# A change to a kernel

A Trainium2 kernel in raw Bass. Each change is traced through the code before it is run; then its result is given, and at the end why.

## The inputs

From the reference program:

~~~python
D_MODEL = 1024
BATCH = 1
SEQ = 256
DEPTH = 2
CHUNK = 64
D_MIX = D_MODEL
HEAD_DIM = 64
LRU_WIDTH = D_MIX // 4
LRU_BLOCKS = 4
LRU_BLOCK_W = LRU_WIDTH // LRU_BLOCKS
LRU_CONV = 4
LRU_C = 8.0
SWA_HEADS = (D_MIX // 4) // HEAD_DIM
SWA_KV_HEADS = 2
SWA_GROUP = SWA_HEADS // SWA_KV_HEADS
SWA_WINDOW = 128
SWA_WIN_CHUNKS = SWA_WINDOW // CHUNK
DIFF_HEADS = (D_MIX // 2) // (2 * HEAD_DIM)
DIFF_VDIM = 2 * HEAD_DIM
Q_BLOCK = 128
REL_BUCKETS = 32
REL_MAX_DIST = 128
N_BIAS_HEADS = SWA_HEADS + DIFF_HEADS
D_FF = 2816
EPS = 1e-6
NEG_INF = -1e30
IN_SPLITS = (
    LRU_WIDTH,
    LRU_WIDTH,
    SWA_HEADS * HEAD_DIM,
    SWA_KV_HEADS * HEAD_DIM,
    SWA_KV_HEADS * HEAD_DIM,
    DIFF_HEADS * 2 * HEAD_DIM,
    DIFF_HEADS * 2 * HEAD_DIM,
    DIFF_HEADS * DIFF_VDIM,
)
D_IN = sum(IN_SPLITS)
IN_OFFSETS = tuple(int(v) for v in np.cumsum(IN_SPLITS)[:-1])
kernel_name = 'hybrid_parallel_heads_streaming_encoder'
~~~

The reference program's inputs, by name, type and shape:

~~~text
x: float32 [1, 256, 1024]
rel_bias: float32 [32, 8]
ffn1_norm_pre: float32 [2, 1024]
ffn1_norm_post: float32 [2, 1024]
ffn1_w_gate: float32 [2, 1024, 2816]
ffn1_w_up: float32 [2, 1024, 2816]
ffn1_w_down: float32 [2, 2816, 1024]
mix_norm_pre: float32 [2, 1024]
mix_norm_post: float32 [2, 1024]
w_in: float32 [2, 1024, 2560]
w_out: float32 [2, 1024, 1024]
lru_conv_w: float32 [2, 4, 256]
lru_conv_b: float32 [2, 256]
lru_w_a: float32 [2, 4, 64, 64]
lru_b_a: float32 [2, 256]
lru_w_x: float32 [2, 4, 64, 64]
lru_b_x: float32 [2, 256]
lru_lambda: float32 [2, 256]
swa_sinks: float32 [2, 4]
diff_lambda_q1: float32 [2, 64]
diff_lambda_k1: float32 [2, 64]
diff_lambda_q2: float32 [2, 64]
diff_lambda_k2: float32 [2, 64]
diff_head_gain: float32 [2, 4, 128]
ffn2_norm_pre: float32 [2, 1024]
ffn2_norm_post: float32 [2, 1024]
ffn2_w_gate: float32 [2, 1024, 2816]
ffn2_w_up: float32 [2, 1024, 2816]
ffn2_w_down: float32 [2, 2816, 1024]
~~~

## The kernel

This version passes the check below. Parts that the changes do not touch are left out, as marked.

~~~python
import math
from contextlib import ExitStack
import numpy as np
import concourse.bass as bass
from concourse import mybir
F32 = mybir.dt.float32
F32R = mybir.dt.float32r
I32 = mybir.dt.int32
ALU = mybir.AluOpType
ACT = mybir.ActivationFunctionType
AX = mybir.AxisListType.X
P = 128
L, S, D, FF = 2, 256, 1024, 2816
NT = S // P
KT = D // P
PAIRS = FF // (2 * P)
UC = 2 * P
HD = 64
HALF = D // 2
EPS = 1e-6
SCALE = HD ** -0.5
NEG = -1e30
RING = 5
LAG = 2
FFN_ORDER = []
# ... lines 26 to 29 left out
TAIL = tuple(range(PAIRS - 1 - LAG, PAIRS))
FFN_ORDER += [("down", pair_) for pair_ in TAIL]
FFN_UNITS = len(FFN_ORDER)
assert FFN_UNITS == 3 * PAIRS
LRU_X, LRU_G, SWQ, SWKV, DQ, DK, DV = "lru_x", "lru_g", "swq", "swkv", "dq", "dk", "dv"
COLUMN = {LRU_X: 0, LRU_G: 256, SWQ: 512, SWKV: 768, DQ: 1024, DK: 1536, DV: 2048}
IN_ORDER = ((DV, 0), (DV, 1), (DQ, 0), (DK, 0), (DQ, 1), (DK, 1), (LRU_X, 0), (SWQ, 0), (SWKV, 0), (LRU_G, 0))
IN_UNITS = len(IN_ORDER)
U_DQ0, U_DK0, U_DQ1, U_DK1, U_LRU_X, U_SWQ, U_SWKV, U_LRU_G = range(2, 10)
OUT_KT = (4, 6, 0, 2)
OUT_A, OUT_B, OUT_LRU, OUT_SWA = range(4)
OUT_UNITS = len(OUT_KT)
MIX_UNITS = IN_UNITS + OUT_UNITS
LAYER_UNITS = 2 * FFN_UNITS + MIX_UNITS
ALL_UNITS = L * LAYER_UNITS
STAGES = 3 * L
JOBS = 3
JOB_A, JOB_B, JOB_SWA = 0, 1, 2
JOB_KT = (4, 6, 2)
SHIFTS = 384
PC_CONV = 0
PC_CB, PC_BA, PC_BX, PC_LAM = 8, 10, 12, 14
PC_N = 16
N_PARAMS = 4 + 2 + 4 + 4 + 3
POOL_LINKS = 8
GELU_C = math.sqrt(2.0 / math.pi)
POST, PRE = 0, 1
def stage_unit(s, n):
    l, part = divmod(s, 3)
    return l * LAYER_UNITS + (0, FFN_UNITS, FFN_UNITS + MIX_UNITS)[part] + n
def ffn_unit(s, kind, pair):
    return stage_unit(s, FFN_ORDER.index((kind, pair)))
def last_unit(s):
    return stage_unit(s, (MIX_UNITS if s % 3 == 1 else FFN_UNITS) - 1)
def ffn_number(s):
    return 2 * (s // 3) + (1 if s % 3 == 2 else 0)
def pair_number(s, i):
    return ffn_number(s) * (PAIRS - 1) + i - 1
def hid_number(s, i):
    return ffn_number(s) * PAIRS + i
def apart_number(l, u, t):
    within = 2 * (u - U_DQ0) + t if u <= U_SWKV else 2 * (U_SWKV - U_DQ0) + 1 + t
    return l * (2 * (IN_UNITS - 2) - 1) + within
def quarter(s, t, h):
    return 4 * s + 2 * t + h
def root_number(s, t, kind):
    if s == 0:
        return t
    return 4 * s - 2 + (t if s == STAGES else 2 * t + kind)
class Chain:
    def __init__(self, eng, sem):
        self.eng, self.sem, self.n = eng, sem, 0
    def link(self, ins):
        self.n += 1
        ins.then_inc(self.sem, 1)
        self.eng.wait_ge(self.sem, self.n)
def program(nc, a, consts, out):
    ctx = ExitStack()
    with ctx:
        def sb(name, shape, dt=F32):
            return ctx.enter_context(nc.sbuf_tensor(name, shape, dt))
        def sem(name):
            return ctx.enter_context(nc.semaphore(name))
        ring_base = (nc.sbuf_base + 31) // 32 * 32
        raw = sb("raw", [P, RING, 2048])
        wlo = nc.alloc_sbuf_tensor_at("wlo", [P, RING, 2048], F32R, offset=ring_base)
        whi = sb("whi", [P, RING, 2048], F32R)
# ... lines 97 to 127 left out
        pool_tmp = sb("pool_tmp", [P, 2, S])
        onehot, vec, table = prob[0:32, 0:SHIFTS], prob[0:8, 512:512 + SHIFTS], prob[0:32, 1000:1008]
        tile_small = up_small
        ss = sb("ss", [P, 2, 2, 2])
# ... lines 132 to 137 left out
        nw = sb("nw", [P, 4, 4])
        sm = sb("sm", [P, 16, 8])
        UP = ctx.enter_context(nc.psum_tensor("UP", [P, 2048], F32))
        Y = ctx.enter_context(nc.psum_tensor("Y", [P, 2048], F32))
        shifts = nc.dram_tensor("shift_rows", [8, SHIFTS], F32, kind="Internal").ap()
        scratch = nc.dram_tensor("shift_scratch", [8, P, SHIFTS], F32, kind="Internal").ap()
        x_loaded = [sem(f"x_loaded{t}") for t in range(NT)]
        consts_loaded, ident_loaded = sem("consts_loaded"), sem("ident_loaded")
        vec_done, vec_copied, vec_stored, vec_spread, shifted_loaded = (
            sem(n) for n in ("vec_done", "vec_copied", "vec_stored", "vec_spread", "shifted_loaded"))
        bias_ready = sem("bias_ready")
        raw_loaded = [sem(f"raw_loaded{i}") for i in range(RING)]
        hi_ready, lo_ready, unit_used = sem("hi_ready"), sem("lo_ready"), sem("unit_used")
        pre_loaded, post_loaded, params_loaded = sem("pre_loaded"), sem("post_loaded"), sem("params_loaded")
        y_banks, y_squared, y_weighed = sem("y_banks"), sem("y_squared"), sem("y_weighed")
        x_half, x_squared = sem("x_half"), sem("x_squared")
        root_base, root_ready = sem("root_base"), sem("root_ready")
        xs_ready, xs_turned, xT_hi, xT_lo = sem("xs_ready"), sem("xs_turned"), sem("xT_hi"), sem("xT_lo")
        tok_first, tok_tanh, tok_hid, tok_turned = (sem(n) for n in ("tok_first", "tok_tanh", "tok_hid", "tok_turned"))
        gate_low, up_low = sem("gate_low"), sem("up_low")
        gate_sum, up_sum = sem("gate_sum"), sem("up_sum")
        gate_tanh, swished = sem("gate_tanh"), sem("swished")
        hid_ready, hid_hi, hid_lo = sem("hid_ready"), sem("hid_hi"), sem("hid_lo")
        first_tile, tile_low, tile_sum, tile_copied = (sem(n) for n in ("first_tile", "tile_low", "tile_sum", "tile_copied"))
        scores_done, logits_ready = sem("scores_done"), sem("logits_ready")
# ... lines 163 to 167 left out
        conv_ready, gates_done, gates_tanh = sem("conv_ready"), sem("gates_done"), sem("gates_tanh")
        decay_tanh, decay_sqrt = sem("decay_tanh"), sem("decay_sqrt")
        g_squared, g_cubed, g_tanh, lru_ready = sem("g_squared"), sem("g_cubed"), sem("g_tanh"), sem("lru_ready")
        dve_order, pool_order, out_done = sem("dve_order"), sem("pool_order"), sem("out_done")
        pad_zero, eps_set = sem("pad_zero"), sem("eps_set")
        block = ctx.enter_context(nc.Block())
        def cols(k, w):
            return w[:, k % RING, :].rearrange("p (k n) -> p k n", k=KT)
        def rows(k, w):
            return w[:, k % RING, :].rearrange("p (k n) -> p k n", k=2)
        def bank(ps, b, lo=0, hi=512):
            return ps[:, 512 * b + lo:512 * b + hi]
        def feature_half(h):
            return slice(HALF * h, HALF * h + HALF)
        def hidden(i):
            r = i % 4
            return yT[:, 2 * r:2 * r + 2, :, :]
        def wait_y_bank(eng, s, b):
            if b < 2 * NT - 1:
                eng.wait_ge(y_banks, s * (2 * NT - 1) + b + 1)
            else:
                eng.wait_ge(unit_used, last_unit(s) + 1)
        def wait_tile_read(eng, l, u, t):
            eng.wait_ge(tile_sum, apart_number(l, u, t) + 1)
        def wait_values_copied(eng, l, n):
            eng.wait_ge(tile_copied, 5 * l + n)
# ... lines 194 to 197 left out
        def maps_hi(t):
            return t[:, 0:1024].rearrange("p (m s) -> p m s", m=4)
        def maps_lo(t):
            return t[:, 1024:1536].rearrange("p (m s) -> p m s", m=4)
        SCORE_BANKS = (bank(Y, 0), bank(Y, 1), bank(Y, 2), bank(Y, 3))
        TURN_HI = (bank(UP, 2), bank(UP, 2), UP[:, 0:1024])
        TURN_LO = (bank(UP, 3), bank(UP, 3), bank(UP, 2))
        VALUES = (bank(UP, 2), bank(UP, 2), bank(UP, 0))
        OUT_TURNED = (bank(UP, 3), bank(UP, 1), bank(UP, 3))
        GATES = (bank(UP, 3), bank(UP, 0))
        @block.sync
        def _(sp):
            def row(t, l):
                return t[l:l + 1, :].rearrange("a n -> (a n)").partition_broadcast(P)
            def load(k, dst, src):
                if k >= RING:
                    sp.wait_ge(unit_used, k - RING + 1)
                sp.dma_start(dst, src).then_inc(raw_loaded[k % RING], 16)
            def load_cols(k, w, l, col):
                load(k, cols(k, raw), w[l].rearrange("(k p) n -> p k n", p=P)[:, :, col:col + UC])
            def load_rows(k, w, l, kt):
                load(k, rows(k, raw), w[l, kt * P:(kt + 2) * P, :].rearrange("(k p) n -> p k n", p=P))
            def load_pre(s):
                if s:
                    sp.wait_ge(xs_ready, quarter(s - 1, 1, 1) + 1)
                l, part = divmod(s, 3)
                sp.dma_start(gains[:, 0, :], row(a[("ffn1_norm_pre", "mix_norm_pre", "ffn2_norm_pre")[part]], l)).then_inc(pre_loaded, 16)
            def load_post(s):
                if s:
                    sp.wait_ge(y_weighed, 4 * s)
                l, part = divmod(s, 3)
                sp.dma_start(gains[:, 1, :], row(a[("ffn1_norm_post", "mix_norm_post", "ffn2_norm_post")[part]], l)).then_inc(post_loaded, 16)
            def ffn(s, first=0):
                l, part = divmod(s, 3)
                wg, wu, wd = (a[("ffn1_w_" if part == 0 else "ffn2_w_") + n] for n in ("gate", "up", "down"))
                for n, (kind, i) in enumerate(FFN_ORDER):
                    k = stage_unit(s, n)
                    if n >= first:
                        if kind == "down":
                            load_rows(k, wd, l, 2 * i)
                        else:
                            load_cols(k, wg if kind == "gate" else wu, l, i * UC)
                    if n == 9:
                        load_post(s)
                    if n == 12 and s + 1 < STAGES:
                        load_pre(s + 1)
            def mixer(s):
                l = s // 3
                for u, (kind, part) in enumerate(IN_ORDER):
                    load_cols(stage_unit(s, u), a["w_in"], l, COLUMN[kind] + UC * part)
                    if u == 7:
                        load_post(s)
                    if u == 8:
                        load_pre(s + 1)
                for n, kt in enumerate(OUT_KT):
                    load_rows(stage_unit(s, IN_UNITS + n), a["w_out"], l, kt)
            sp.dma_start(x[:, 0, :], a["x"][0, 0:P, :]).then_inc(x_loaded[0], 16)
            sp.dma_start(ident[:, :], consts["ident"][:, :]).then_inc(ident_loaded, 16)
            load_pre(0)
            load_cols(0, a["ffn1_w_gate"], 0, 0)
            sp.dma_start(x[:, 1, :], a["x"][0, P:2 * P, :]).then_inc(x_loaded[1], 16)
            for s in range(STAGES):
                if s % 3 == 1:
                    mixer(s)
                else:
                    ffn(s, 1 if s == 0 else 0)
            for t in range(NT):
                for h in range(2):
                    sp.wait_ge(x_half, quarter(STAGES - 1, t, h) + 1)
                    sp.dma_start(out[0, t * P:(t + 1) * P, feature_half(h)], x[:, t, feature_half(h)]).then_inc(out_done, 16)
            sp.wait_ge(out_done, 16 * 2 * NT)
        @block.gpsimd
        def _(pool):
            G = nc.gpsimd
            def row(t, l):
                return t[l:l + 1, :].rearrange("a n -> (a n)").partition_broadcast(P)
            def small_parameters(l):
                if l:
                    pool.wait_ge(x_half, quarter(3 * l - 2, 1, 1) + 1)
                pool.wait_ge(pad_zero, 1)
                for i, name in enumerate(("lru_conv_b", "lru_b_a", "lru_b_x", "lru_lambda")):
                    pool.dma_start(par[:, PC_CB + 2 * i:PC_CB + 2 * i + 2].unsqueeze(2),
                                   a[name].rearrange("l (t p) -> l p t", p=P)[l:l + 1].rearrange("a p t -> p t a"),
                                   allow_slow_non_contiguous=True).then_inc(params_loaded, 16)
                for t in range(2):
                    pool.dma_start(par[:, PC_CONV + 4 * t:PC_CONV + 4 * t + 4].unsqueeze(2),
                                   a["lru_conv_w"][l:l + 1, :, t * P:(t + 1) * P].rearrange("a j p -> p j a"),
                                   allow_slow_non_contiguous=True).then_inc(params_loaded, 16)
                for i, name in enumerate(("lru_w_a", "lru_w_x")):
                    for h in range(2):
# ... lines 288 to 293 left out
                pool.dma_start(laminit[:, :], row(consts["laminit"], l)).then_inc(params_loaded, 16)
            pool.dma_start(onehot[:, :], consts["onehot"][:, :]).then_inc(consts_loaded, 16)
            pool.dma_start(table[:, :], a["rel_bias"][:, :]).then_inc(consts_loaded, 16)
            pool.wait_ge(vec_copied, 1)
            pool.dma_start(shifts[:, :], vec[:, :]).then_inc(vec_stored, 16)
            pool.wait_ge(hi_ready, 8)
            small_parameters(0)
            pool.wait_ge(hi_ready, 12)
            pool.wait_ge(vec_stored, 16)
            pool.dma_start(scratch[:, :, :], shifts[:, :].unsqueeze(1).to_broadcast([8, P, SHIFTS])).then_inc(vec_spread, 16)
            pool.wait_ge(vec_spread, 16)
            pool.dma_start(bias[:, :, :], bass.AP(scratch.tensor, P - 1, [[SHIFTS - 1, P], [P * SHIFTS, 8], [1, S]]))\
# ... lines 306 to 317 left out
                def per_tile(c, step=1):
                    return par[:, c:c + step + 1:step].unsqueeze(2).to_broadcast([P, 2, S])
# ... lines 320 to 328 left out
        def _(pe):
            def unit_ready(k):
                pe.wait_ge(hi_ready, k + 1)
                pe.wait_ge(lo_ready, k + 1)
            def keep_clock(n):
                for _ in range(n):
                    nc.tensor.matmul(bank(UP, 3, 0, P), ident[:, :], ident[:, :], start=True, stop=True)
            def feature_tile(dst, k, c):
                h, o = cols(k, whi), cols(k, wlo)
                for kt in range(KT):
                    nc.tensor.matmul(dst[:, 0:2 * S], h[:, kt, c:c + P], xT[:, kt, :, :].rearrange("p h s -> p (h s)"),
                                     start=kt == 0, stop=False, skip_group_check=True)
                    mm = nc.tensor.matmul(dst[:, S:2 * S], o[:, kt, c:c + P], xT[:, kt, 0, :],
                                          start=False, stop=kt == KT - 1, skip_group_check=True)
                return mm
            def token_rows(k, parts, t, b, first, last):
                h, o = rows(k, whi), rows(k, wlo)
                for n, (act_hi, act_lo) in enumerate(parts):
                    for stat, mov, start, stop in ((act_hi, h, first and n == 0, False), (act_hi, o, False, False),
                                                   (act_lo, h, False, last and n == len(parts) - 1)):
                        mm = nc.tensor.matmul(bank(Y, 2 * t + b), stat[:, t * P:(t + 1) * P],
                                              mov[:, n, 512 * b:512 * b + 512], start=start, stop=stop)
                return mm
            def both_banks(k, parts, t, first=False):
                h, o = rows(k, whi), rows(k, wlo)
                for n, (act_hi, act_lo) in enumerate(parts):
                    for stat, mov, start in ((act_hi, h, first and n == 0), (act_hi, o, False), (act_lo, h, False)):
                        for b in range(2):
                            mm = nc.tensor.matmul(bank(Y, 2 * t + b), stat[:, t * P:(t + 1) * P],
                                                  mov[:, n, 512 * b:512 * b + 512], start=start, stop=False)
                return mm
            def turn(s, t, h):
                pe.wait_ge(xs_ready, quarter(s, t, h) + 1)
                for kt in range(4 * h, 4 * h + 4):
                    tr = nc.tensor.transpose(UP[:, 1024 * t + P * kt:1024 * t + P * kt + P],
                                             xs[:, t, kt * P:(kt + 1) * P], ident[:, :])
                tr.then_inc(xs_turned, 1)
            def token_units(s, t, first_signal):
                units = stage_unit(s, 0), stage_unit(s, 1)
                tok = slice(t * P, t * P + P)
                for n, k in enumerate(units):
                    unit_ready(k)
                    for kt in range(KT):
                        if n == 0 and kt % 4 == 0:
                            pe.wait_ge(xT_hi, quarter(s, t, kt // 4) + 1)
                        dst = bank(Y, 2 * t + n, 0, UC)
                        nc.tensor.matmul(dst, xT[:, kt, 0, tok], cols(k, whi)[:, kt, :], start=kt == 0, stop=False)
                        nc.tensor.matmul(dst, xT[:, kt, 0, tok], cols(k, wlo)[:, kt, :], start=False, stop=False)
                for n, k in enumerate(units):
                    for kt in range(KT):
                        if n == 0 and kt % 4 == 0:
                            pe.wait_ge(xT_lo, quarter(s, t, kt // 4) + 1)
                        mm = nc.tensor.matmul(bank(Y, 2 * t + n, 0, UC), xT[:, kt, 1, tok], cols(k, whi)[:, kt, :],
                                              start=False, stop=kt == KT - 1)
                    mm.then_inc(unit_used if t else first_signal, 1)
            def enter(s, first_signal, turned_parts):
                for h in range(turned_parts, 2):
                    turn(s, 0, h)
                token_units(s, 0, first_signal)
                if s:
                    pe.wait_ge(x_half, quarter(s - 1, 1, 0) + 1)
                    keep_clock(3)
                    pe.wait_ge(x_squared, quarter(s, 1, 1) + 1)
                    keep_clock(3)
                for h in range(2):
                    turn(s, 1, h)
                token_units(s, 1, first_signal)
            def ffn(s):
                f = ffn_number(s)
                def hidden_parts(i):
                    return [(hidden(i)[:, n, 0, :], hidden(i)[:, n, 1, :]) for n in range(2)]
                def hidden_ready(i):
                    pe.wait_ge(hid_lo, hid_number(s, i) + 1)
                def gate_unit(i):
                    k = ffn_unit(s, "gate", i)
                    if i > 1:
                        pe.wait_ge(gate_sum, pair_number(s, i - 1) + 1)
                    unit_ready(k)
                    feature_tile(bank(UP, 0), k, 0)
                    feature_tile(bank(UP, 1), k, P).then_inc(unit_used, 1)
                def up_unit(i):
                    k = ffn_unit(s, "up", i)
                    if i > 1:
                        pe.wait_ge(up_sum, pair_number(s, i - 1) + 1)
                    unit_ready(k)
                    feature_tile(bank(UP, 2), k, 0)
                    feature_tile(bank(UP, 3), k, P).then_inc(unit_used, 1)
                def turn_first_pair():
                    for t in range(NT):
                        pe.wait_ge(tok_hid, 2 * f + t + 1)
                        for c in range(2):
                            tr = nc.tensor.transpose(bank(Y, 0, S * c + P * t, S * c + P * t + P),
                                                     hid[:, t, c * P:(c + 1) * P], ident[:, :])
                    tr.then_inc(tok_turned, 1)
                pe.wait_ge(xT_lo, quarter(s, 1, 1) + 1)
                gate_unit(1)
                turn_first_pair()
                up_unit(1)
                for i in range(2, PAIRS):
                    gate_unit(i)
                    up_unit(i)
                    if i < PAIRS - 1:
                        k = ffn_unit(s, "down", i - LAG)
                        unit_ready(k)
                        hidden_ready(i - LAG)
                        both_banks(k, hidden_parts(i - LAG), 0, i == LAG)
                        both_banks(k, hidden_parts(i - LAG), 1, i == LAG).then_inc(unit_used, 1)
                for i in TAIL:
                    k = ffn_unit(s, "down", i)
                    unit_ready(k)
                    hidden_ready(i)
                    if i < TAIL[-1]:
                        both_banks(k, hidden_parts(i), 0)
                    else:
                        for b in range(2):
                            token_rows(k, hidden_parts(i), 0, b, False, True).then_inc(y_banks, 1)
                for i in TAIL:
                    k = ffn_unit(s, "down", i)
                    if i < TAIL[-1]:
                        both_banks(k, hidden_parts(i), 1).then_inc(unit_used, 1)
                    else:
                        token_rows(k, hidden_parts(i), 1, 0, False, True).then_inc(y_banks, 1)
                        if s + 1 < STAGES:
                            turn(s + 1, 0, 0)
                        token_rows(k, hidden_parts(i), 1, 1, False, True).then_inc(unit_used, 1)
            def scores(l, j):
                u = {JOB_A: U_DK0, JOB_B: U_DK1, JOB_SWA: U_SWKV}[j]
# ... lines 456 to 472 left out
            def turned_weights(j):
                return logit if j == JOB_SWA else prob
# ... lines 475 to 504 left out
            def turn_output(l, j):
                pe.wait_ge(att_ready, l * JOBS + j + 1)
                for t in range(NT):
                    for f in range(2):
                        tr = nc.tensor.transpose(OUT_TURNED[j][:, (2 * f + t) * P:(2 * f + t) * P + P], att[:, 2 * t + f, :],
                                                 ident[:, :])
                tr.then_inc(attT_done, 1)
# ... lines 512 to 520 left out
            def mixer(s):
# ... lines 522 to 542 left out
                def out_unit(n):
                    return stage_unit(s, IN_UNITS + n)
                def mixed(n):
                    kt = OUT_KT[n]
                    return [(yT[:, kt + i, 0, :], yT[:, kt + i, 1, :]) for i in range(2)]
                def out_ready(n, order):
                    unit_ready(out_unit(n))
                    pe.wait_ge(mix_lo, l * OUT_UNITS + order)
# ... lines 551 to 579 left out
                out_ready(OUT_A, 1)
                both_banks(out_unit(OUT_A), mixed(OUT_A), 0, True)
                wait_tile_read(pe, l, U_LRU_G, 1)
                turn_output(l, JOB_B)
                both_banks(out_unit(OUT_A), mixed(OUT_A), 1, True).then_inc(unit_used, 1)
                out_ready(OUT_B, 2)
                pe.wait_ge(gates_tanh, 2 * l + 2)
# ... lines 587 to 589 left out
                both_banks(out_unit(OUT_B), mixed(OUT_B), 1).then_inc(unit_used, 1)
                turn_output(l, JOB_SWA)
                out_ready(OUT_LRU, 3)
                both_banks(out_unit(OUT_LRU), mixed(OUT_LRU), 0)
                out_ready(OUT_SWA, 4)
                for b in range(2):
                    token_rows(out_unit(OUT_SWA), mixed(OUT_SWA), 0, b, False, True).then_inc(y_banks, 1)
                both_banks(out_unit(OUT_LRU), mixed(OUT_LRU), 1).then_inc(unit_used, 1)
                token_rows(out_unit(OUT_SWA), mixed(OUT_SWA), 1, 0, False, True).then_inc(y_banks, 1)
                token_rows(out_unit(OUT_SWA), mixed(OUT_SWA), 1, 1, False, True).then_inc(unit_used, 1)
                turn(s + 1, 0, 0)
            pe.wait_ge(ident_loaded, 16)
            keep_clock(6)
            pe.wait_ge(consts_loaded, 32)
            nc.tensor.matmul(UP[0:8, 0:SHIFTS], table[:, :], onehot[:, :], start=True, stop=True).then_inc(vec_done, 1)
            pe.wait_ge(vec_copied, 1)
            for s in range(STAGES):
                enter(s, first_tile if s % 3 == 1 else tok_first, 1 if s else 0)
                if s % 3 == 1:
                    mixer(s)
                else:
                    ffn(s)
        @block.scalar
        def _(act):
            A = nc.scalar
            def split(k):
                if k >= ALL_UNITS:
                    return
                act.wait_ge(raw_loaded[k % RING], (k // RING + 1) * 16)
                if k >= RING:
                    act.wait_ge(unit_used, k - RING + 1)
                A.activation(whi[:, k % RING, :], raw[:, k % RING, :], ACT.Copy).then_inc(hi_ready, 1)
            def square_y(s, t, b):
                wait_y_bank(act, s - 1, 2 * t + b)
                A.activation(junk[:, feature_half(b)], bank(Y, 2 * t + b), ACT.Square,
                             accum_out=ss[:, t, POST, b:b + 1]).then_inc(y_squared, 1)
            def square_x(s, t, h):
                if s:
                    act.wait_ge(x_half, quarter(s - 1, t, h) + 1)
                else:
                    act.wait_ge(x_loaded[t], 16)
                A.activation(junk[:, feature_half(h)], x[:, t, feature_half(h)], ACT.Square,
                             accum_out=ss[:, t, PRE, h:h + 1]).then_inc(x_squared, 1)
            def norm_root(s, t, kind):
                factor = 1.0 if kind == PRE or (s - 1) % 3 == 1 else 0.5
                if kind == POST:
                    act.wait_ge(y_squared, quarter(s - 1, t, 1) + 1)
                else:
                    act.wait_ge(x_squared, quarter(s, t, 1) + 1)
                act.wait_ge(root_base, root_number(s, t, kind) + 1)
                A.activation(root[:, t, kind:kind + 1], ss[:, t, kind, 1:2], ACT.Sqrt, scale=1.0 / (D * factor * factor),
                             bias=base_sum[:, t, kind:kind + 1]).then_inc(root_ready, 1)
            def turned_hi(s, t, h):
                act.wait_ge(xs_turned, quarter(s, t, h) + 1)
                A.activation(xT[:, 4 * h:4 * h + 4, 0, t * P:t * P + P],
                             bank(UP, 2 * t + h).rearrange("p (k s) -> p k s", k=4), ACT.Copy).then_inc(xT_hi, 1)
            def load_root_table():
                act.wait_ge(eps_set, 1)
                A.activation(nw[:, 3, 3:4], epsb[:, :], ACT.Sqrt)
            def enter(s, splits):
                for t in range(NT):
                    if s:
                        square_y(s, t, 0)
                        if t:
                            turned_hi(s, 0, 1)
                        square_y(s, t, 1)
                        norm_root(s, t, POST)
                        if t == 0:
                            for k in splits:
                                split(k)
                    for h in range(2):
                        square_x(s, t, h)
                    norm_root(s, t, PRE)
                    if s == 0 and t == 1:
                        split(1)
                    for h in range(2):
                        if not (s and t == 0 and h == 1):
                            turned_hi(s, t, h)
                    if s == 0 and t == 0:
                        split(0)
            def ffn(s):
                f = ffn_number(s)
                def hidden_hi(i):
                    act.wait_ge(hid_ready, pair_number(s, i) + 1)
                    if i >= 4:
                        act.wait_ge(unit_used, ffn_unit(s, "down", i - 4) + 1)
                    A.activation(hidden(i)[:, :, 0, :], hid[:, :, :], ACT.Copy).then_inc(hid_hi, 1)
                def token_tanh(t):
                    if t == 0:
                        act.wait_ge(tok_first, 2 * f + 1)
                    else:
                        act.wait_ge(unit_used, ffn_unit(s, "gate", 0) + 1)
                    A.activation(tanh[:, t, :], bank(Y, 2 * t, 0, UC), ACT.Tanh, scale=0.5).then_inc(tok_tanh, 1)
                def first_hidden_hi():
                    act.wait_ge(tok_turned, f + 1)
                    A.activation(hidden(0)[:, :, 0, :], bank(Y, 0).rearrange("p (c s) -> p c s", c=2), ACT.Copy).then_inc(hid_hi, 1)
                def gate_parts(i, lead):
                    act.wait_ge(unit_used, ffn_unit(s, "gate", i) + 1)
                    A.activation(gate_small[:, :, :], UP[:, 0:1024].rearrange("p (f c) -> p f c", f=2)[:, :, S:2 * S],
                                 ACT.Copy).then_inc(gate_low, 1)
                    lead()
                    act.wait_ge(gate_sum, pair_number(s, i) + 1)
                    if i == 1:
                        act.wait_ge(tok_hid, 2 * f + 2)
                    A.activation(tanh[:, :, :], gate[:, :, :], ACT.Tanh, scale=0.5).then_inc(gate_tanh, 1)
                def up_parts(i):
                    act.wait_ge(unit_used, ffn_unit(s, "up", i) + 1)
                    A.activation(up_small[:, :, :], UP[:, 1024:2048].rearrange("p (f c) -> p f c", f=2)[:, :, S:2 * S],
                                 ACT.Copy).then_inc(up_low, 1)
                split(stage_unit(s, 2))
                token_tanh(0)
                split(stage_unit(s, 3))
                token_tanh(1)
                split(stage_unit(s, 4))
                split(stage_unit(s, 5))
                for i in range(1, PAIRS):
                    ahead = 4 if i < PAIRS - 1 else 3
                    gate_parts(i, lambda: split(ffn_unit(s, "gate", i) + 4))
                    if i == 1:
                        first_hidden_hi()
                    up_parts(i)
                    split(ffn_unit(s, "up", i) + 4)
                    hidden_hi(i)
                    if LAG <= i < PAIRS - 1:
                        split(ffn_unit(s, "down", i - LAG) + 4)
                    if s % 3 == 0 and i == 3:
                        small_parameters(s // 3)
                load_root_table()
            def mixer(s):
                l = s // 3
                def values_copy(u, t):
                    if t == 0:
                        act.wait_ge(first_tile, l * IN_UNITS + u + 1)
                    else:
                        act.wait_ge(unit_used, stage_unit(s, u) + 1)
                    A.activation(dv[:, t, S * u:S * u + S], bank(Y, 2 * t + u, 0, UC), ACT.Copy).then_inc(tile_copied, 1)
                def tile(u, t):
                    if t:
                        act.wait_ge(unit_used, stage_unit(s, u) + 1)
                    else:
                        act.wait_ge(first_tile, l * IN_UNITS + u + 1)
                    if u == U_SWKV and t == 1:
                        A.activation(swv[:, :, :].rearrange("p t n -> p (t n)"), bank(UP, 1, 0, S), ACT.Copy).then_inc(tile_copied, 1)
                        return
                    n = apart_number(l, u, t)
                    if n > 1:
                        act.wait_ge(tile_sum, n - 1)
                    A.activation(tile_small[:, n % 2, :], bank(UP, t, S, 2 * S), ACT.Copy).then_inc(tile_low, 1)
                def exps(j, between):
                    act.wait_ge(logits_ready, l * JOBS + j + 1)
# ... lines 740 to 749 left out
                def copy_turned(j):
                    act.wait_ge(turned, l * JOBS + j + 1)
                    n, probT = (4, logit) if j == JOB_SWA else (2, prob)
                    A.activation(probT[:, 0:2 * n * P], TURN_HI[j][:, 0:2 * n * P], ACT.Copy)
                    A.activation(probT[:, 1024:1024 + n * P], TURN_LO[j][:, 0:n * P], ACT.Copy).then_inc(turned_copied, 1)
                def square_output(j):
                    act.wait_ge(att_done, l * JOBS + j + 1)
                    A.activation(junk[:, 0:512], VALUES[j], ACT.Square).then_inc(att_squared, 1)
                def output_hi(j):
                    act.wait_ge(attT_done, l * JOBS + j + 1)
                    kt = JOB_KT[j]
                    A.activation(yT[:, kt:kt + 2, 0, :], OUT_TURNED[j].rearrange("p (f s) -> p f s", f=2), ACT.Copy).then_inc(mix_hi, 1)
                def gate_tanhs(g):
                    act.wait_ge(gates_done, 2 * l + g + 1)
                    act.wait_ge(sp_ready, l + 1)
                    for t in range(2):
                        th = A.activation(lru_tanh[:, g, t, :], GATES[g][:, S * t:S * t + S], ACT.Tanh,
                                          scale=0.5, bias=sm[:, 14, 2 * g + t:2 * g + t + 1])
                    th.then_inc(gates_tanh, 1)
# ... lines 769 to 776 left out
                def sp(n):
                    split(stage_unit(s, n))
# ... lines 779 to 827 left out
                act.wait_ge(lru_ready, l + 1)
                A.activation(yT[:, 0:2, 0, :], lru_out[:, :, :], ACT.Copy).then_inc(mix_hi, 1)
                output_hi(JOB_SWA)
                sp(15)
            def small_parameters(l):
                act.wait_ge(sp_abs, l + 1)
                A.activation(sm[:, 8, 0:2], sm[:, 7, 0:2], ACT.Exp, scale=-1.0)
                A.activation(sm[:, 0, 4:6], sm[:, 0, 0:2], ACT.Exp).then_inc(sp_exp, 1)
            load_root_table()
            for s in range(STAGES):
                enter(s, [stage_unit(s, 1)] if s and s % 3 != 2 else [])
                if s % 3 == 1:
                    mixer(s)
                else:
                    ffn(s)
            for t in range(NT):
                for b in range(2):
                    square_y(STAGES, t, b)
                norm_root(STAGES, t, POST)
        @block.vector
        def _(dve):
            chain = Chain(dve, dve_order)
            link = chain.link
            V = nc.vector
            def split(k):
                if k >= ALL_UNITS:
                    return
                dve.wait_ge(hi_ready, k + 1)
                V.tensor_tensor(wlo[:, k % RING, :], raw[:, k % RING, :], whi[:, k % RING, :].bitcast(F32),
                                ALU.subtract).then_inc(lo_ready, 1)
            def rsqrt4(y, sums, scale, eps):
                v, half, w, t = (nw[:, i, 0:4] for i in range(4))
                def times_squared(factor):
                    link(V.tensor_tensor(w, y, y, ALU.mult))
                    link(V.tensor_tensor(w, w, factor, ALU.mult))
                link(V.tensor_scalar(v, sums, scale, eps, ALU.mult, ALU.add))
                V.tensor_scalar(half, v, -0.5, None, ALU.mult)
                link(V.tensor_scalar(y.bitcast(I32), v.bitcast(I32), -0.5, 1597463007.0, ALU.mult, ALU.add))
                times_squared(v)
                link(V.tensor_scalar(t, w, 0.375, -1.25, ALU.mult, ALU.add))
                link(V.tensor_tensor(t, t, w, ALU.mult))
                link(V.scalar_tensor_tensor(y, t, 1.875, y, ALU.add, ALU.mult))
                times_squared(half)
                link(V.scalar_tensor_tensor(y, w, 1.5, y, ALU.add, ALU.mult))
            def norm_base(s, t, kind):
                factor = 1.0 if kind == PRE or (s - 1) % 3 == 1 else 0.5
                scale, eps = 1.0 / (D * factor * factor), EPS / (factor * factor)
                if kind == POST:
# ... lines 876 to 880 left out
            def norm_scale(s, t, kind):
                factor = 1.0 if kind == PRE or (s - 1) % 3 == 1 else 0.5
                y, w, half = rs[:, t, kind:kind + 1], rw[:, t, kind:kind + 1], half_sum[:, t, kind, 1:2]
                if kind == POST:
# ... lines 885 to 892 left out
            def weigh_y(s, t, b):
                dve.wait_ge(post_loaded, 16 * s)
                dve.wait_ge(y_squared, quarter(s - 1, t, b) + 1)
                V.tensor_tensor(xs[:, t, feature_half(b)], bank(Y, 2 * t + b), gains[:, 1, feature_half(b)], ALU.mult).then_inc(y_weighed, 1)
            def add_y(s, t, h):
                dve.wait_ge(y_weighed, quarter(s - 1, t, h) + 1)
                part = x[:, t, feature_half(h)]
                V.scalar_tensor_tensor(part, xs[:, t, feature_half(h)], rs[:, t, POST:POST + 1], part, ALU.mult, ALU.add).then_inc(x_half, 1)
            def weigh_x(s, t, h):
                dve.wait_ge(pre_loaded, 16 * (s + 1))
                if s:
                    dve.wait_ge(x_half, quarter(s - 1, t, h) + 1)
                V.scalar_tensor_tensor(xs[:, t, feature_half(h)], x[:, t, feature_half(h)], rs[:, t, PRE:PRE + 1],
                                       gains[:, 0, feature_half(h)], ALU.mult, ALU.mult).then_inc(xs_ready, 1)
            def turned_lo(s, t, h):
                dve.wait_ge(xT_hi, quarter(s, t, h) + 1)
                tok = slice(t * P, t * P + P)
                V.tensor_tensor(xT[:, 4 * h:4 * h + 4, 1, tok], bank(UP, 2 * t + h).rearrange("p (k s) -> p k s", k=4),
                                xT[:, 4 * h:4 * h + 4, 0, tok].bitcast(F32), ALU.subtract).then_inc(xT_lo, 1)
            def post(s, t, between=lambda: None):
                weigh_y(s, t, 0)
                norm_base(s, t, POST)
                between()
                weigh_y(s, t, 1)
                norm_scale(s, t, POST)
                for h in range(2):
                    add_y(s, t, h)
            def pre(s, t):
                norm_base(s, t, PRE)
                norm_scale(s, t, PRE)
                for h in range(2):
                    weigh_x(s, t, h)
            def enter(s, splits):
                if s:
                    post(s, 0)
                    for k in splits:
                        split(k)
                    pre(s, 0)
                    post(s, 1, lambda: turned_lo(s, 0, 0))
                    turned_lo(s, 0, 1)
                    pre(s, 1)
                else:
                    pre(0, 0)
                    turned_lo(0, 0, 0)
                    turned_lo(0, 0, 1)
                    split(0)
                    pre(0, 1)
                    split(1)
                turned_lo(s, 1, 0)
                turned_lo(s, 1, 1)
            def ffn(s):
                f = ffn_number(s)
                def token_hidden(t):
                    dve.wait_ge(tok_tanh, 2 * f + t + 1)
                    link(V.scalar_tensor_tensor(gate[:, t, :], tanh[:, t, :], 1.0, bank(Y, 2 * t, 0, UC), ALU.add, ALU.mult))
                    if t == 0:
                        dve.wait_ge(tok_first, 2 * f + 2)
                    else:
                        dve.wait_ge(unit_used, ffn_unit(s, "up", 0) + 1)
                    V.scalar_tensor_tensor(hid[:, t, :], gate[:, t, :], 0.5, bank(Y, 2 * t + 1, 0, UC), ALU.mult, ALU.mult).then_inc(tok_hid, 1)
                def first_hidden_lo():
                    dve.wait_ge(hid_hi, hid_number(s, 0) + 1)
                    V.tensor_tensor(hidden(0)[:, :, 1, :], bank(Y, 0).rearrange("p (c s) -> p c s", c=2),
                                    hidden(0)[:, :, 0, :].bitcast(F32), ALU.subtract).then_inc(hid_lo, 1)
                def hidden_lo(i):
                    dve.wait_ge(hid_hi, hid_number(s, i) + 1)
                    V.tensor_tensor(hidden(i)[:, :, 1, :], hid[:, :, :], hidden(i)[:, :, 0, :].bitcast(F32), ALU.subtract).then_inc(hid_lo, 1)
                def gate_parts(i, lead):
                    dve.wait_ge(gate_low, pair_number(s, i) + 1)
                    if i > 1:
                        dve.wait_ge(hid_ready, pair_number(s, i - 1) + 1)
                    else:
                        dve.wait_ge(tok_hid, 2 * f + 2)
                    V.tensor_tensor(gate[:, :, :], UP[:, 0:1024].rearrange("p (f c) -> p f c", f=2)[:, :, 0:S],
                                    gate_small[:, :, :], ALU.add).then_inc(gate_sum, 1)
                    lead()
                    dve.wait_ge(gate_tanh, pair_number(s, i) + 1)
                    V.scalar_tensor_tensor(gate[:, :, :], tanh[:, :, :], 1.0, gate[:, :, :], ALU.add, ALU.mult).then_inc(swished, 1)
                def up_parts(i):
                    dve.wait_ge(up_low, pair_number(s, i) + 1)
                    V.tensor_tensor(up[:, :, :], UP[:, 1024:2048].rearrange("p (f c) -> p f c", f=2)[:, :, 0:S],
                                    up_small[:, :, :], ALU.add).then_inc(up_sum, 1)
                    dve.wait_ge(swished, pair_number(s, i) + 1)
                    dve.wait_ge(up_sum, pair_number(s, i) + 1)
                    if i == 1:
                        dve.wait_ge(tok_turned, f + 1)
                    V.scalar_tensor_tensor(hid[:, :, :], gate[:, :, :], 0.5, up[:, :, :], ALU.mult, ALU.mult).then_inc(hid_ready, 1)
                split(stage_unit(s, 2))
                token_hidden(0)
                split(stage_unit(s, 3))
                token_hidden(1)
                split(stage_unit(s, 4))
                split(stage_unit(s, 5))
                for i in range(1, PAIRS):
                    gate_parts(i, lambda: split(ffn_unit(s, "gate", i) + 4))
                    if i == 1:
                        first_hidden_lo()
                    up_parts(i)
                    split(ffn_unit(s, "up", i) + 4)
                    hidden_lo(i)
                    if LAG <= i < PAIRS - 1:
                        split(ffn_unit(s, "down", i - LAG) + 4)
                    if s % 3 == 0 and i == 3:
                        small_parameters(s // 3)
# ... lines 997 to 1019 left out
            def mixer(s):
                l = s // 3
                def sp(n):
                    split(stage_unit(s, n))
# ... lines 1024 to 1106 left out
                def output_lo(n, kt, src):
                    dve.wait_ge(mix_hi, l * OUT_UNITS + n)
                    V.tensor_tensor(yT[:, kt:kt + 2, 1, :], src, yT[:, kt:kt + 2, 0, :].bitcast(F32), ALU.subtract).then_inc(mix_lo, 1)
                def job_lo(j, n):
                    output_lo(n, JOB_KT[j], OUT_TURNED[j].rearrange("p (f s) -> p f s", f=2))
                def recurrence_inputs():
                    dve.wait_ge(decay_tanh, l + 1)
                    dve.wait_ge(gates_tanh, 2 * l + 2)
                    dve.wait_ge(gates_done, 2 * l + 2)
                    link(V.scalar_tensor_tensor(lru_conv[:, :, :], lru_tanh[:, 1, :, :], 1.0, lru_conv[:, :, :], ALU.add, ALU.mult))
                    link(V.scalar_tensor_tensor(lru_conv[:, :, :], lru_a[:, :, :], 1.0, lru_conv[:, :, :], ALU.add, ALU.mult))
                def recurrence():
                    dve.wait_ge(decay_sqrt, l + 1)
                    link(V.tensor_tensor(lru_conv[:, :, :], lru_conv[:, :, :], lru_sqrt[:, :, :], ALU.mult))
                    for t in range(2):
                        ins = V.tensor_tensor_scan(lru_out[:, t, :], lru_a[:, t, :], lru_conv[:, t, :], 0.0, ALU.mult, ALU.add)
                    link(ins)
                    V.scalar_tensor_tensor(lru_out[:, :, :], lru_out[:, :, :], 0.25, lru_gtanh[:, :, :], ALU.mult, ALU.mult).then_inc(lru_ready, 1)
                def gelu_gate():
                    dve.wait_ge(g_tanh, l + 1)
                    link(V.scalar_tensor_tensor(lru_gtanh[:, :, :], lru_gtanh[:, :, :], 1.0, lg[:, :, :], ALU.add, ALU.mult))
# ... lines 1128 to 1161 left out
                job_lo(JOB_B, 2)
                sp(13)
                gelu_gate()
                recurrence()
                job_output(JOB_SWA)
                output_lo(3, 0, lru_out[:, :, :])
                sp(14)
                job_lo(JOB_SWA, 4)
                sp(15)
            V.memset(epsb[:, :], EPS).then_inc(eps_set, 1)
            V.memset(lx[:, :, 0:3], 0.0)
            V.memset(lruw[:, :, :, :], 0.0).then_inc(pad_zero, 1)
            dve.wait_ge(vec_done, 1)
            V.tensor_copy(vec[:, :], UP[0:8, 0:SHIFTS]).then_inc(vec_copied, 1)
            for s in range(STAGES):
                enter(s, [stage_unit(s, 1)] if s and s % 3 != 2 else [])
                if s % 3 == 1:
                    mixer(s)
                else:
                    ffn(s)
            for t in range(NT):
                post(STAGES, t)
def shape_constants():
    rel = np.arange(SHIFTS) - (S - 1)
    side, exact = 16, 8
    n = np.abs(rel)
# ... lines 1188 to 1191 left out
    return {
        "onehot": (np.arange(32)[:, None] == bucket[None, :]).astype(np.float32),
        "ident": np.eye(P, dtype=np.float32),
        "laminit": np.array([[v, 1.0 - v] for v in init], np.float32),
    }
NAMES = ["x", "rel_bias", "ffn1_norm_pre", "ffn1_norm_post", "ffn1_w_gate", "ffn1_w_up", "ffn1_w_down",
# ... lines 1198 to 1201 left out
def kernel(**inputs):
# ... lines 1203 to 1206 left out
    for name in NAMES:
        arr = np.ascontiguousarray(inputs[name])
        arrays[f"in_{name}"] = arr
        a[name] = nc.dram_tensor(f"in_{name}", arr.shape, mybir.dt.from_np(arr.dtype), kind="ExternalInput").ap()
    for name, arr in shape_constants().items():
        arrays[f"const_{name}"] = arr
        consts[name] = nc.dram_tensor(f"const_{name}", arr.shape, F32, kind="ExternalInput").ap()
    out = nc.dram_tensor("out_dram", (1, S, D), F32, kind="ExternalOutput").ap()
# ... lines 1215 to 1218 left out
~~~

## The check

Each version is built for the chip and then run in the instruction-level simulator with its race detector on. The run must end, and the outputs must be finite and agree with the reference within bounds. A version can fail by a data race, a semaphore race, a deadlock, NaN or inf, wrong values, a read of memory that it has not written, or a refusal by the build. The simulator fills memory that was never written with NaN and refuses most reads of bytes that still belong to an earlier tile. The race detector takes semaphore waits and drains, with what follows from them, as order. Queue order serves between TensorE's matmuls and transposes, except in the row-tile case below; on another engine it does not order a compute instruction's write after an earlier compute instruction's read, whatever the distance. It also counts as data races, when nothing orders them, two engines on one PSUM bank and 32-partition quadrant, reads included; two matmuls from different row tiles of one tiling mode into one bank and quadrant; and two Pool instructions in which different Q7 cores both read or both write the same 16 partitions, the cores being counted from each operand's start partition. A wait on an engine's compute instruction covers its earlier compute instructions. Most reads of SBUF or PSUM bytes last written under another tensor's name are refused, padding included.

## Change 1, to the kernel above

~~~diff
--- before.py
+++ after.py
@@ -147,6 +147,7 @@
             sem(n) for n in ("vec_done", "vec_copied", "vec_stored", "vec_spread", "shifted_loaded"))
         bias_ready = sem("bias_ready")
         raw_loaded = [sem(f"raw_loaded{i}") for i in range(RING)]
+        first_hi, first_lo = sem("first_hi"), sem("first_lo")
         hi_ready, lo_ready, unit_used = sem("hi_ready"), sem("lo_ready"), sem("unit_used")
         pre_loaded, post_loaded, params_loaded = sem("pre_loaded"), sem("post_loaded"), sem("params_loaded")
         y_banks, y_squared, y_weighed = sem("y_banks"), sem("y_squared"), sem("y_weighed")
@@ -177,6 +178,8 @@
             return w[:, k % RING, :].rearrange("p (k n) -> p k n", k=2)
         def bank(ps, b, lo=0, hi=512):
             return ps[:, 512 * b + lo:512 * b + hi]
+        def loaded_count(k):
+            return 16 * (k // RING + 1) + (16 if k % RING == 0 else 0)
         def feature_half(h):
             return slice(HALF * h, HALF * h + HALF)
         def hidden(i):
@@ -254,13 +257,16 @@
             sp.dma_start(x[:, 0, :], a["x"][0, 0:P, :]).then_inc(x_loaded[0], 16)
             sp.dma_start(ident[:, :], consts["ident"][:, :]).then_inc(ident_loaded, 16)
             load_pre(0)
-            load_cols(0, a["ffn1_w_gate"], 0, 0)
+            for h in range(2):
+                sp.dma_start(cols(0, raw)[:, 4 * h:4 * h + 4, :],
+                             a["ffn1_w_gate"][0, HALF * h:HALF * h + HALF, 0:UC].rearrange("(k p) n -> p k n", p=P)).then_inc(raw_loaded[0], 16)
+            load_cols(1, a["ffn1_w_up"], 0, 0)
             sp.dma_start(x[:, 1, :], a["x"][0, P:2 * P, :]).then_inc(x_loaded[1], 16)
             for s in range(STAGES):
                 if s % 3 == 1:
                     mixer(s)
                 else:
-                    ffn(s, 1 if s == 0 else 0)
+                    ffn(s, 2 if s == 0 else 0)
             for t in range(NT):
                 for h in range(2):
                     sp.wait_ge(x_half, quarter(STAGES - 1, t, h) + 1)
@@ -367,8 +373,14 @@
                 units = stage_unit(s, 0), stage_unit(s, 1)
                 tok = slice(t * P, t * P + P)
                 for n, k in enumerate(units):
-                    unit_ready(k)
+                    if k or t:
+                        unit_ready(k)
                     for kt in range(KT):
+                        if k == t == kt == 0:
+                            pe.wait_ge(first_hi, 1)
+                            pe.wait_ge(first_lo, 1)
+                        elif k == t == 0 and kt == 4:
+                            unit_ready(k)
                         if n == 0 and kt % 4 == 0:
                             pe.wait_ge(xT_hi, quarter(s, t, kt // 4) + 1)
                         dst = bank(Y, 2 * t + n, 0, UC)
@@ -385,7 +397,10 @@
                 for h in range(turned_parts, 2):
                     turn(s, 0, h)
                 token_units(s, 0, first_signal)
-                if s:
+                if s == 0:
+                    pe.wait_ge(consts_loaded, 32)
+                    nc.tensor.matmul(UP[0:8, 0:SHIFTS], table[:, :], onehot[:, :], start=True, stop=True).then_inc(vec_done, 1)
+                else:
                     pe.wait_ge(x_half, quarter(s - 1, 1, 0) + 1)
                     keep_clock(3)
                     pe.wait_ge(x_squared, quarter(s, 1, 1) + 1)
@@ -421,6 +436,8 @@
                                                      hid[:, t, c * P:(c + 1) * P], ident[:, :])
                     tr.then_inc(tok_turned, 1)
                 pe.wait_ge(xT_lo, quarter(s, 1, 1) + 1)
+                if s == 0:
+                    pe.wait_ge(vec_copied, 1)
                 gate_unit(1)
                 turn_first_pair()
                 up_unit(1)
@@ -599,10 +616,7 @@
                 token_rows(out_unit(OUT_SWA), mixed(OUT_SWA), 1, 1, False, True).then_inc(unit_used, 1)
                 turn(s + 1, 0, 0)
             pe.wait_ge(ident_loaded, 16)
-            keep_clock(6)
-            pe.wait_ge(consts_loaded, 32)
-            nc.tensor.matmul(UP[0:8, 0:SHIFTS], table[:, :], onehot[:, :], start=True, stop=True).then_inc(vec_done, 1)
-            pe.wait_ge(vec_copied, 1)
+            keep_clock(12)
             for s in range(STAGES):
                 enter(s, first_tile if s % 3 == 1 else tok_first, 1 if s else 0)
                 if s % 3 == 1:
@@ -615,10 +629,14 @@
             def split(k):
                 if k >= ALL_UNITS:
                     return
-                act.wait_ge(raw_loaded[k % RING], (k // RING + 1) * 16)
+                act.wait_ge(raw_loaded[k % RING], loaded_count(k))
                 if k >= RING:
                     act.wait_ge(unit_used, k - RING + 1)
                 A.activation(whi[:, k % RING, :], raw[:, k % RING, :], ACT.Copy).then_inc(hi_ready, 1)
+            def split_first(h):
+                act.wait_ge(raw_loaded[0], 16 * h + 16)
+                part = slice(1024 * h, 1024 * h + 1024)
+                A.activation(whi[:, 0, part], raw[:, 0, part], ACT.Copy).then_inc(hi_ready if h else first_hi, 1)
             def square_y(s, t, b):
                 wait_y_bank(act, s - 1, 2 * t + b)
                 A.activation(junk[:, feature_half(b)], bank(Y, 2 * t + b), ACT.Square,
@@ -660,13 +678,14 @@
                     for h in range(2):
                         square_x(s, t, h)
                     norm_root(s, t, PRE)
-                    if s == 0 and t == 1:
-                        split(1)
+                    if s == t == 0:
+                        split_first(0)
                     for h in range(2):
                         if not (s and t == 0 and h == 1):
                             turned_hi(s, t, h)
-                    if s == 0 and t == 0:
-                        split(0)
+                    if s == t == 0:
+                        split_first(1)
+                        split(1)
             def ffn(s):
                 f = ffn_number(s)
                 def hidden_hi(i):
@@ -855,6 +874,10 @@
                 dve.wait_ge(hi_ready, k + 1)
                 V.tensor_tensor(wlo[:, k % RING, :], raw[:, k % RING, :], whi[:, k % RING, :].bitcast(F32),
                                 ALU.subtract).then_inc(lo_ready, 1)
+            def split_first(h):
+                dve.wait_ge(hi_ready if h else first_hi, 1)
+                part = slice(1024 * h, 1024 * h + 1024)
+                V.tensor_tensor(wlo[:, 0, part], raw[:, 0, part], whi[:, 0, part].bitcast(F32), ALU.subtract).then_inc(lo_ready if h else first_lo, 1)
             def rsqrt4(y, sums, scale, eps):
                 v, half, w, t = (nw[:, i, 0:4] for i in range(4))
                 def times_squared(factor):
@@ -933,13 +956,17 @@
                     pre(s, 1)
                 else:
                     pre(0, 0)
+                    split_first(0)
                     turned_lo(0, 0, 0)
                     turned_lo(0, 0, 1)
-                    split(0)
+                    split_first(1)
+                    split(1)
                     pre(0, 1)
-                    split(1)
                 turned_lo(s, 1, 0)
                 turned_lo(s, 1, 1)
+                if s == 0:
+                    dve.wait_ge(vec_done, 1)
+                    V.tensor_copy(vec[:, :], UP[0:8, 0:SHIFTS]).then_inc(vec_copied, 1)
             def ffn(s):
                 f = ffn_number(s)
                 def token_hidden(t):
@@ -1171,8 +1198,6 @@
             V.memset(epsb[:, :], EPS).then_inc(eps_set, 1)
             V.memset(lx[:, :, 0:3], 0.0)
             V.memset(lruw[:, :, :, :], 0.0).then_inc(pad_zero, 1)
-            dve.wait_ge(vec_done, 1)
-            V.tensor_copy(vec[:, :], UP[0:8, 0:SHIFTS]).then_inc(vec_copied, 1)
             for s in range(STAGES):
                 enter(s, [stage_unit(s, 1)] if s and s % 3 != 2 else [])
                 if s % 3 == 1:
~~~

### Trace

1. The hunks, in order.
 - New semaphores `first_hi` and `first_lo`.
 - `loaded_count(k)` adds 16 for every unit of ring slot 0.
 - sync: unit 0 arrives as two DMAs into halves of `raw` slot 0, each adding 16 to `raw_loaded[0]`. Unit 1 is loaded before `x[:, 1, :]`, and `ffn` starts at n = 2.
 - tensor, `token_units`: unit 0, t = 0 waits on `first_hi` and `first_lo`, then on `unit_ready(0)` at kt = 4.
 - tensor, `enter(0)`: the table×onehot matmul into `UP[0:8, 0:384]` (bank 0) moves here. `ffn(0)` waits `vec_copied`. The prologue becomes `keep_clock(12)`.
 - scalar: `split` uses `loaded_count`. `split_first(0)`, `split_first(1)` and `split(1)` fall in t = 0.
 - vector: `split_first` is added, the order in `enter(0)` changes, and the `vec` copy moves to its end.

2. Slot geometry. A slot holds 2048 columns, viewed by `cols` as 8 groups of 256. `cols(0, raw)[:, 4 * h:4 * h + 4, :]` is columns 1024h to 1024h + 1023, the same range as `part = slice(1024 * h, 1024 * h + 1024)`. The source rows `HALF * h:HALF * h + HALF` are 512 rows, rearranged with p = 128 to k = 4. Both sides are [128, 4, 256], and DRAM to SBUF is a legal plain copy. Matmuls kt 0 to 3 read only half 0. This closes.

3. Load counts. Unit 0 adds 32 to `raw_loaded[0]`. Unit 5 then brings 48, and `loaded_count(5)` = 16·2 + 16 = 48. Unit 10 gives 64 and 64. For slot 1, `loaded_count(1)` = 16 and `loaded_count(6)` = 32, as before. The last unit of slot 0 keeps the same offset of 16. Unit 5 is loaded only after `unit_used >= 1`, which follows the use of unit 0 and so both halves. The full counts are sound.

4. The partial count. The sync queue issues h = 0 and h = 1 back to back, with `.then_inc(raw_loaded[0], 16)` on each and no wait between. ScalarE runs `act.wait_ge(raw_loaded[0], 16 * h + 16)`, so h = 0 waits for 16 while up to 32 may arrive. Can the 16 come from something other than the first DMA? Each DMA is spread over SDMA engines that finish independently. The Trainium skill's page "DMA: Bandwidth & Descriptors" says that with two DMAs in flight on one semaphore, early completions of the second fill the count before the first has fully landed. It also says that completion is not FIFO per issuing engine.
 With both slowest dims 128 on the SBUF side and whatever divisor the DRAM side allows, at most 16 increments come from each DMA. Eight from the first and eight from the second reach 16. The wait can therefore be met by different increments.

5. Does another wait order the two DMAs? Between them the sync engine has none. ScalarE, before `split_first(0)`, has waited for `x_loaded[0]` through `square_x`, and for `root_base`, which VectorE raises within `pre(0, 0)`. Neither concerns `raw_loaded[0]`. VectorE's `pre_loaded` covers an earlier DMA only, and `x_loaded[1]` is a later one. Nothing holds the second half back until ScalarE has passed the wait for 16. The wait for 32 in `split_first(1)` is a full count and comes after the half-0 activation.
 So the semaphore race stands on the printed lines. As a consequence, the activation's read of `raw[:, 0, 0:1024]` is not ordered after the first DMA's write either.

6. Comparison with the shared counters already in the kernel. `consts_loaded` is waited at 32, the sum of its two DMAs. `out_done` is waited at 64, all four. `pre_loaded` is waited at 16(s + 1), but a later `load_pre(s)` waits for `xs_ready` of the previous stage, whose producer waited the earlier count. `raw_loaded` of one slot advances only through `unit_used`. In these printed uses one increment set can meet each wait; the new 16 of 32 does not share that property.

7. Hi and lo counts. `split_first(1)` makes `hi_ready` 1 and `split(1)` makes it 2. The first half raises `first_hi` alone. VectorE likewise raises `first_lo`, then `lo_ready` 1 and 2. PE waits `first_hi` and `first_lo` at kt = 0, and `unit_ready(0)` at kt = 4. The half-0 `wlo` write is read after `first_lo`, the rest after `lo_ready`. For t = 1, `if k or t` waits again. Closed.

8. Progress. Could the new order deadlock? ScalarE's `split_first(0)` needs only the load. `turned_hi(0, 0, 0)` needs PE's turn, which needs `xs_ready` from `pre(0, 0)`. VectorE's `split_first(0)` comes after `pre(0, 0)` and needs `first_hi`. `split(1)` on VectorE needs `hi_ready` 2, issued by ScalarE without a wait on t = 1. `pre(0, 1)` then follows. No cycle.

9. Bank 0 of `UP`. Before the moved matmul, `token_units(0, 0)` waits `xT_lo` up to 2, so both `turned_lo` reads of banks 0 and 1 are done, and those follow `xT_hi`. The t = 1 turns use banks 2 and 3. VectorE copies bank 0 after `vec_done`, and `gate_unit(1)`, the next writer of bank 0, comes after `pe.wait_ge(vec_copied, 1)`. The twelve `keep_clock` matmuls write bank 3, and the later turn into it is TensorE after TensorE. Closed.

10. The pool side of the move. `vec_copied` gates the `shifts` store, and `onehot` and `table` are covered by `consts_loaded` 32 before the matmul. The Pool engine then waits `hi_ready` 8, which PE and the splits reach without anything more from Pool. `vec_copied` needs `consts_loaded`, raised by DMAs issued before that wait. No cycle here.

11. Weighing. Data layout, counts, bank order and progress close. The one open place is met very early: ScalarE's wait for 16 on `raw_loaded[0]` with two unordered DMAs of 16 each outstanding. It does not depend on an unlucky schedule for the missing order to exist, and it is a wait that different increments can meet. The related unordered read of `raw` is a consequence and ranks behind it. The forecast is a semaphore race on `raw_loaded[0]`.

Verdict before the run: it fails with a semaphore race (chance of passing: 6 in 100).

### Result

The version failed with a semaphore race.

~~~text
SemaphoreRace: Activation (I-6444) waits for semaphore $110 raw_loaded0 >= 16, which can be met by SP (I-56) (incremented it to 16) and also by SP (I-57) (incremented it to 32): on hardware the wait may pass after either.
~~~

## Trying a fix

Step 4 of the trace found it. Activation (I-6444) is the scalar `split_first(0)` wait for 16 on `raw_loaded0`; SP (I-56) and SP (I-57) are the two half loads, reaching 16 and 32. Step 5 finds no order between them. Each half needs its own semaphore.

~~~diff
--- before.py
+++ after.py
@@ -148,5 +148,5 @@
         bias_ready = sem("bias_ready")
         raw_loaded = [sem(f"raw_loaded{i}") for i in range(RING)]
-        first_hi, first_lo = sem("first_hi"), sem("first_lo")
+        first_loaded, first_hi, first_lo = sem("first_loaded"), sem("first_hi"), sem("first_lo")
         hi_ready, lo_ready, unit_used = sem("hi_ready"), sem("lo_ready"), sem("unit_used")
         pre_loaded, post_loaded, params_loaded = sem("pre_loaded"), sem("post_loaded"), sem("params_loaded")
@@ -180,5 +180,5 @@
             return ps[:, 512 * b + lo:512 * b + hi]
         def loaded_count(k):
-            return 16 * (k // RING + 1) + (16 if k % RING == 0 else 0)
+            return 16 * (k // RING + 1)
         def feature_half(h):
             return slice(HALF * h, HALF * h + HALF)
@@ -260,5 +260,5 @@
             for h in range(2):
                 sp.dma_start(cols(0, raw)[:, 4 * h:4 * h + 4, :],
-                             a["ffn1_w_gate"][0, HALF * h:HALF * h + HALF, 0:UC].rearrange("(k p) n -> p k n", p=P)).then_inc(raw_loaded[0], 16)
+                             a["ffn1_w_gate"][0, HALF * h:HALF * h + HALF, 0:UC].rearrange("(k p) n -> p k n", p=P)).then_inc(raw_loaded[0] if h else first_loaded, 16)
             load_cols(1, a["ffn1_w_up"], 0, 0)
             sp.dma_start(x[:, 1, :], a["x"][0, P:2 * P, :]).then_inc(x_loaded[1], 16)
@@ -635,5 +635,5 @@
                 A.activation(whi[:, k % RING, :], raw[:, k % RING, :], ACT.Copy).then_inc(hi_ready, 1)
             def split_first(h):
-                act.wait_ge(raw_loaded[0], 16 * h + 16)
+                act.wait_ge(raw_loaded[0] if h else first_loaded, 16)
                 part = slice(1024 * h, 1024 * h + 1024)
                 A.activation(whi[:, 0, part], raw[:, 0, part], ACT.Copy).then_inc(hi_ready if h else first_hi, 1)
~~~

`first_loaded` receives only the first half's 16, and `raw_loaded[0]` only the second half's 16 before unit 5. Unit 5 waits for `unit_used`, which follows both halves' splits, and then brings 32, matching the restored `loaded_count(5)`. VectorE inherits the first load through `first_hi`. One more semaphore is used. The moved matmul and `vec` copy appear ordered, so the remaining risk is a fault that the first one hid. Chance of passing: 88 in 100.

The patched version passed the check.

The run confirms that the race is gone and that it hid no second fault in the check; the patched version was not run on a chip. The patch cures the fault: each wait for 16 now has one DMA that can meet it. It gives up no overlap and no part of the change but the extra 16 in `loaded_count`, and costs one semaphore. The printed lines show no other partial wait to mend.

## Why change 1 failed

The deciding rule is that a DMA's increments come from engines that finish independently, so a wait for part of what two DMAs in flight add to one semaphore does not tell which has landed; the Trainium skill's page "DMA: Bandwidth & Descriptors" gives it. Before the change unit 0 was one DMA, and 16 was its full count. The page reports stale partitions on trn2 in such a case, so a chip could split half 0 from bytes not yet landed (not run).

The trace in hindsight. Step 4 decided it, with step 5 showing that no other wait holds the second DMA back. Recounted, `token_units(0, 0)` waits `xT_lo` up to 2, and `hi_ready` reaches 1 at `split_first(1)` and 2 at `split(1)`. The counts in step 3 fit the failing version: unit 0 adds 32, unit 5 brings 48, and `loaded_count(5)` is 48. In the patched version unit 5 brings 32.

The patched version keeps the half split, the moved bank 0 matmul and the new order, so in the check steps 2 and 7 to 10 hold. Step 5's remark on `root_base` leans on `norm_base`, partly left out, but the finding does not need it. The unordered read of `raw` has the same cause and goes with it.

To carry over. When one load is split into several DMAs that stay in flight together, check whether any wait uses a partial sum of their shared semaphore: a partial sum does not tell which bytes have landed; the full total, or a semaphore for each part, does.
